# A change to a kernel

A Trainium2 kernel in raw Bass. Each change is traced through the code before it is run; then its result is given, and at the end why.

## The inputs

From the reference program:

~~~python
D_MODEL = 1024
BATCH = 1
SEQ = 512
DEPTH = 1
CTX_LEN = 256
GRID_W = 64
EPS = 1e-6
CHUNK = 128
A_GROUPS = 8
A_WIDTH = 1024
A_GROUP_DIM = A_WIDTH // A_GROUPS
N_HEADS = 16
N_KV_HEADS = 4
HEAD_DIM = 64
B_WIDTH = N_HEADS * HEAD_DIM
KV_WIDTH = N_KV_HEADS * HEAD_DIM
WINDOW = 128
BLOCK = 128
ROPE_BASE = 10000.0
N_EXPERTS = 16
CAPACITY_FACTOR = 2
D_EXPERT = 2048
OFF_U = 0
OFF_VA = OFF_U + A_WIDTH
OFF_Q = OFF_VA + A_WIDTH
OFF_K = OFF_Q + B_WIDTH
OFF_VB = OFF_K + KV_WIDTH
OFF_GATE = OFF_VB + KV_WIDTH
IN_COLS = OFF_GATE + 2 * D_MODEL
N_META = 16
N_DIR = 2
RWKV_HEADS = 8
RWKV_WIDTH = RWKV_HEADS * HEAD_DIM
DECAY_LORA = 64
ICL_LORA = 64
GATE_LORA = 160
LNX_EPS = 64e-5
ATTN_Q_HEADS = 8
ATTN_KV_HEADS = 2
ATTN_GROUP = ATTN_Q_HEADS // ATTN_KV_HEADS
ATTN_Q_WIDTH = ATTN_Q_HEADS * HEAD_DIM
ATTN_KV_WIDTH = ATTN_KV_HEADS * HEAD_DIM
Q_BLOCK = 128
ROPE_THETA = 10000.0
AXIS_DIM = HEAD_DIM // 2
AXIS_FREQS = AXIS_DIM // 2
D_FF = 4 * D_MODEL
NORM_EPS = 1e-6
def setup_inputs(seed=0):
    out = dict(first_inputs(seed))
    for name, value in second_inputs(seed + 1).items():
        if name != "x":
            out[name + "_2"] = value
    for name, value in third_inputs(seed + 2).items():
        if name != "x":
            out[name + "_3"] = value
    return out
def setup_inputs(seed=0):
    import zlib
    import numpy as np
    out = dict(_drawn_inputs(seed))
    spreads = {}
    factors = {'norm1_g': 2.829,
     'b_merge_gate': 8.0,
     'gmlp_ln_g': 4.497,
     'gmlp_ln_b': 8.0,
     'b_spatial': 8.0,
     'attn_sink': 64.0,
     'norm2_g': 3.139,
     'k_norm_g_2': 2.892,
     'pre_norm_3': 8.0,
     'post_norm_3': 8.0,
     'even_conv_b_3': 64.0,
     'ret_gn_3': 200.0,
     'q_a_norm_3': 8.0,
     'kv_a_norm_3': 8.0}
    for name, (base, spread) in spreads.items():
        noise = np.random.default_rng([zlib.crc32(name.encode()), seed]).standard_normal(out[name].shape)
        drawn = base * np.exp(spread * noise) if base else spread * noise
        out[name] = __import__('jax').numpy.asarray(drawn.astype(out[name].dtype))
    for name, factor in factors.items():
        out[name] = (out[name] * factor).astype(out[name].dtype)
    return out
~~~

## The kernel

This version passes the check below. Parts that the changes do not touch are left out, as marked.

~~~python
from contextlib import ExitStack, contextmanager
import numpy as np
import concourse.bass as bass
from concourse import mybir
ALU = mybir.AluOpType
ACT = mybir.ActivationFunctionType
AX = mybir.AxisListType
F32 = mybir.dt.float32
I32 = mybir.dt.int32
P = 128
D = 1024
KC = D // P
SEQ = 512
# ... lines 14 to 16 left out
SLOTS = 4
# ... lines 18 to 54 left out
    before = np.where(a[None] >= a[:, None], 0, neg)
    after = np.where(a[None] <= a[:, None], 0, neg)
# ... lines 57 to 60 left out
    before = [p < f, p > f]
# ... lines 62 to 84 left out
    at, where = 0, {}
# ... lines 86 to 97 left out
        self.sem, self.base, self.sent = sem, 0, 0
    def add(self, by):
        self.sent += by
        return by
    def at(self, n):
        return self.base + n
    def close(self):
        self.base += self.sent
        self.sent = 0
class Chain:
    def __init__(self, engine, count):
        self.engine, self.count = engine, count
    def __call__(self, ins):
        ins.then_inc(self.count.sem, self.count.add(1))
        self.engine.wait_ge(self.count.sem, self.count.at(self.count.sent))
# ... lines 113 to 119 left out
        self.slab = [self.slabs[:, i * self.slab_cols:(i + 1) * self.slab_cols] for i in range(7)]
# ... lines 121 to 126 left out
        self.small = sb("small", [P, 64])
        self.work = sb("work", [P, 2300])
        self.psum = ctx.enter_context(nc.psum_tensor("banks", [P, BANKS * 512], F32))
# ... lines 130 to 140 left out
        self.dve_step, self.act_step, self.pool_step = count("dve_step"), count("act_step"), count("pool_step")
# ... lines 142 to 165 left out
        self.tiles, self.named, self.issued, self.done = [], {}, 0, 0
# ... lines 167 to 170 left out
    def c(self, area, name, rows=slice(0, P)):
# ... lines 172 to 174 left out
    def col(self, name, i, rows=slice(0, P)):
        at = self.pcols[name] + i
        return self.param[rows, at:at + 1]
    def use_params(self, which, at=0):
        first = at
# ... lines 180 to 209 left out
        self.slot, self.turn, self.before, last, turns = [], [], [], {}, [0] * slots
# ... lines 211 to 245 left out
class DenseStage:
    def __init__(self, core, jobs, banks=range(BANKS), before=(), lanes=(), loads=(), pool_too=False):
        self.pool_too, self.later = pool_too, 0
        self.core, self.banks, self.before, self.lanes, self.loads = core, list(banks), before, lanes, loads
        self.ready = {}
        self.emptied = {"act": core.read_act, "dve": core.read_dve}
        self.work, self.units, self.first = [], [], {}
        count, full, nb = {"act": 0, "dve": 0}, 0, len(self.banks)
# ... lines 254 to 272 left out
    def after(self, name, i, other, j, by=1):
        self.ready[self.first[name] + i] = [lambda pe, k: self.wait_evicted(pe, other, j + by * k)]
    def wait_evicted(self, engine, name, i):
        unit = self.units[self.first[name] + i]
        sem = self.emptied[unit["by"]]
        engine.wait_ge(sem.sem, sem.at(unit["nth"]))
    def tensor(self, pe):
        core = self.core
        at = 0
        for group, gs in self.work:
            kcs = sum(kc for _, _, kc, _ in group)
            for n, kk0, kc, cw in group:
                core.weight_ready(pe, n)
                w = core.ring_tile(n)
                for i, u in enumerate(gs):
                    out = u["bank"][0:u["m"], 0:u["nn"]]
                    if kk0 == 0 and u["old"]:
                        freed = self.emptied[u["old"]["by"]]
                        pe.wait_ge(freed.sem, freed.at(u["old"]["nth"]))
# ... lines 292 to 304 left out
    def evictions(self, which, engine):
        core = self.core
        for group, gs in self.work:
            for t in range(len(group)):
                for u in gs:
                    if t == len(group) - 1:
# ... lines 311 to 315 left out
                            u["evict"](which, u["bank"][0:u["m"], 0:u["nn"]]).then_inc(self.emptied[which].sem, self.emptied[which].add(1))
                        if u["post"] and u["post"][0] == which:
# ... lines 318 to 323 stand in the diff
                pass
        later = self.later if name == "dve" else 0
        lanes = [(skip + later, (step for side in sides for step in side.steps(name, engine))) for skip, sides in self.lanes]
        for i, _ in enumerate(main):
            for skip, lane in lanes:
                if i >= skip:
                    next(lane, None)
        for _, lane in lanes:
            for _ in lane:
                pass
    def run(self):
        core = self.core
        with core.stage() as block:
            @block.tensor
            def _(pe):
                self.woven("pe", pe, self.tensor(pe))
            @block.sync
            def _(sp):
                for dst, src in self.loads:
                    sp.dma_start(dst, src).then_inc(core.loaded.sem, core.loaded.add(16))
                core.done = self.last_tile + 1
                core.issue_weights(sp, core.done)
                if self.transfers:
                    self.transfers(sp)
                if self.loads:
                    sp.wait_ge(core.loaded.sem, core.loaded.at(16 * len(self.loads)))
            @block.scalar
            def _(act):
                self.woven("act", act, self.evictions("act", act))
            @block.vector
            def _(dve):
                self.woven("dve", dve, self.evictions("dve", dve))
# ... lines 356 to 362 stand in the diff
    def pe(self, pe):
        return iter(())
    act = dve = pool = pe
    def ready(self, pe, k):
# ... lines 367 to 371 left out
            def _(sp):
                ahead(sp)
        @block.tensor
        def _(pe):
            for side in sides:
                for _ in side.steps("pe", pe):
                    pass
        @block.scalar
        def _(act):
            for side in sides:
                for _ in side.steps("act", act):
                    pass
        @block.vector
        def _(dve):
            for side in sides:
                for _ in side.steps("dve", dve):
                    pass
def units_of(x, tokens, read, by="act", post=None, first=0):
    def groups_for(c0, cw):
        for c in range(0, cw, P):
            m = min(P, cw - c)
            for t0, t1 in splits_of(tokens):
                ch = first + (c0 + c) // P
                yield (m, t1 - t0, lambda w, k, kk, c=c, m=m, t0=t0, t1=t1: (w[:, k, c:c + m], x(kk)[:, t0:t1]), by,
                       lambda eng, ps, ch=ch, t0=t0, t1=t1: read(eng, ps, ch, t0, t1),
                       post and (post[0], lambda eng, ch=ch, t0=t0, t1=t1: post[1](eng, ch, t0, t1)))
    return groups_for
# ... lines 399 to 402 left out
class Norm(Side):
    def __init__(self, core, sems, x, kc, tokens, squares, out, gain, n, eps=1e-6, shift=None, square=None, post=None, banks=(0, 2, 6),
                 keep=None, root_at=32):
        self.parted = False
        self.core, self.s, self.x, self.kc, self.tokens, self.squares, self.out = core, core.side[sems], x, kc, tokens, squares, out
        self.gain, self.n, self.eps, self.shift, self.square, self.post = gain, n, eps, shift, square, post
        self.wide = min(4, kc) if kc != 3 else 2
        bank = lambda i: core.psum[:, 512 * i:]
        self.part, self.sums, self.spread = bank(banks[0])[:, 0:tokens], bank(banks[1]), bank(banks[2])[:, 0:tokens]
# ... lines 412 to 414 left out
        sem = self.s["shifted" if self.shift else "chunk"]
# ... lines 416 to 425 left out
    def pe_sums(self, pe):
        core, s, mm, tokens = self.core, self.s, self.core.nc.tensor.matmul, self.tokens
        g, rows = self.wide, slice(0, 32 * self.wide)
# ... lines 429 to 438 left out
        pe.wait_ge(s["kept"].sem, s["kept"].at(1))
        for i, (t0, m) in enumerate(token_tiles(tokens)):
# ... lines 441 to 444 left out
        core, s, mm, tokens = self.core, self.s, self.core.nc.tensor.matmul, self.tokens
        if not self.parted:
            pe.wait_ge(s["inverse"].sem, s["inverse"].at(1))
        for i, (t0, m) in enumerate(token_tiles(tokens)):
# ... lines 449 to 453 left out
        core, s, nc, tokens = self.core, self.s, self.core.nc, self.tokens
# ... lines 455 to 458 left out
        rows = slice(0, 32 * self.wide)
        act.wait_ge(s["summed"].sem, s["summed"].at(1))
        nc.scalar.copy(self.keep[rows], self.part[rows]).then_inc(s["kept"].sem, s["kept"].add(1))
# ... lines 462 to 464 left out
        ins = root(core, self.root[:, 0:full], self.sums[:, 0:full], self.n, self.eps)
# ... lines 466 to 480 left out
        core, s, nc, tokens = self.core, self.s, self.core.nc, self.tokens
# ... lines 482 to 489 left out
        ins = nc.vector.reciprocal(self.root[:, 0:full], self.root[:, 0:full])
# ... lines 491 to 503 left out
                self.post(k).then_inc(s["step"].sem, s["step"].add(1))
# ... lines 505 to 543 left out
        self.pe, self.act, self.dve, self.ready = norm.pe_spread, norm.act_shift, norm.dve_scale, norm.ready
class TwoNorms(Side):
    def __init__(self, core, sems, x, squares, gain_squared, gain, out, keeps, root, meta=None):
        self.core, self.s, self.x, self.squares, self.gain_squared, self.gain, self.out = core, core.side[sems], x, squares, gain_squared, gain, out
        self.keeps, self.meta = keeps, meta
        self.part, self.sums, self.second = core.bank[0:2], core.bank[2], core.bank[3]
        self.first, self.both, self.spread_meta = core.bank[5], core.bank[7], core.bank[6][:, SEQ - META:SEQ]
# ... lines 551 to 554 left out
        core, s, mm = self.core, self.s, self.core.nc.tensor.matmul
# ... lines 556 to 567 left out
        for i, kept in enumerate(("kept", "shifted")):
# ... lines 569 to 581 left out
        core, s, nc = self.core, self.s, self.core.nc
        act.wait_ge(s["summed"].sem, s["summed"].at(1))
        nc.scalar.copy(self.keeps[0], self.part[0]).then_inc(s["kept"].sem, s["kept"].add(1))
# ... lines 585 to 593 left out
        step = Chain(dve, s["step"])
# ... lines 595 to 630 left out
        self.core, self.s, self.x, self.gain, self.out = core, core.side[sems], x, gain, out
# ... lines 632 to 636 left out
        core, s, mm, ident = self.core, self.s, self.core.nc.tensor.matmul, self.core.c("common", "ident")
# ... lines 638 to 650 left out
    def __init__(self, core, sems, x, chunks, tokens, squares, keep, sel, pick, per, n, eps, gain, out, banks, root, first=None,
                 after=None, scale=None, floor=None):
        self.after, self.scale, self.floor = after, scale, floor
        self.core, self.s, self.x, self.chunks, self.tokens, self.squares, self.keep = core, core.side[sems], x, chunks, tokens, squares, keep
# ... lines 655 to 657 left out
        self.part, self.sums, self.spread = bank(banks[0])[:, 0:tokens], bank(banks[1]), [bank(b)[:, 0:tokens] for b in banks[2:]]
        self.first = first
        tiles = token_tiles(tokens)
        self.col = lambda t, c: (t * chunks + c) * per
    def pe(self, pe):
        core, s, mm, tokens, per = self.core, self.s, self.core.nc.tensor.matmul, self.tokens, self.per
        for i, cs in enumerate(self.groups):
            if i:
                pe.wait_ge(s["kept"].sem, s["kept"].at(i))
# ... lines 667 to 673 left out
            pe.wait_ge(s["kept"].sem, s["kept"].at(i + 1))
# ... lines 675 to 696 left out
        core, s, nc, tokens = self.core, self.s, self.core.nc, self.tokens
# ... lines 698 to 706 left out
            nc.scalar.copy(self.keep[rows], self.part[rows]).then_inc(s["kept"].sem, s["kept"].add(1))
# ... lines 708 to 711 left out
        ins = root(core, self.root[:, 0:self.col(full, 0)], self.sums[:, 0:self.col(full, 0)], self.n, self.eps)
# ... lines 713 to 719 left out
        core, s, nc, tokens = self.core, self.s, self.core.nc, self.tokens
        for _ in self.groups:
# ... lines 722 to 842 left out
def token_groups(x, tokens, c, cw, read, by, c0=0):
    for t in range(0, tokens, P):
        m = min(P, tokens - t)
        yield (m, cw, lambda w, k, kk, t=t, m=m: (x[:, kk, t:t + m], w[:, k, c:c + cw]), by,
               lambda eng, ps, t=t // P: read(eng, ps, t, c0))
# ... lines 848 to 856 left out
def load(core, pairs):
    with core.stage() as block:
        @block.sync
        def _(sp):
            for dst, src in pairs:
                sp.dma_start(dst, src).then_inc(core.loaded.sem, core.loaded.add(16))
            core.issue_weights(sp, core.done)
            sp.wait_ge(core.loaded.sem, core.loaded.at(16 * len(pairs)))
class At:
    def __init__(self, tensor, at):
        self.tensor, self.at = tensor, at
# ... lines 868 to 874 stand in the diff
    stat = [core.small[:, 8 * i:8 * i + 8] for i in range(2)]
    one_pass = dv == 64
    s_ready, s_read, m_ready, e_ready, n_ready, t_ready, t_read, o_ready, o_read = (
        core.att[k] for k in ("s_ready", "s_read", "m_ready", "e_ready", "n_ready", "t_ready", "t_read", "o_ready", "o_read"))
    score = [core.psum[:, 1024 * h:1024 * (h + 1)] for h in range(2)]
    turned, result = core.psum[:, 4 * 512:7 * 512], core.bank[7]
# ... lines 881 to 886 stand in the diff
                m, heads = pairs[i][0], pairs[i][1]
                if i >= 1:
# ... lines 889 to 1229 left out
        def _(sp):
            for dst, src in pairs:
                sp.dma_start(dst, src).then_inc(core.loaded.sem, core.loaded.add(16))
            core.issue_weights(sp, 0)
            core.issue_weights(sp, 2)
            landed_at["context"] = at_context.at(at_context.add(16))
            sp.dma_start(ctx_x, dram["ctx"]).then_inc(at_context.sem, 16)
            landed_at["tables"] = at_tables.at(at_tables.add(16))
            sp.dma_start(core.area[:, 0:width], dram["first"]).then_inc(at_tables.sem, 16)
            core.done = 4
            core.issue_weights(sp, 4)
# ... lines 1241 to 1271 left out
        def _(act):
            def rows(i):
                act.wait_ge(core.weight_used.sem, i + 1)
                nc.scalar.copy(rows_a[:, i, :], core.bank[3 + i % 3][:, :]).then_inc(core.ada["rows"].sem, core.ada["rows"].add(1))
            loaded(act, 3)
            act.wait_ge(core.ada["cleared"].sem, core.ada["cleared"].at(1))
            nc.scalar.activation(silu_c[:, :, 0:2], cols("cc", 0, 16).rearrange("p (k j) -> p k j", j=2),
                                 ACT.Silu).then_inc(core.ada["silu"].sem, core.ada["silu"].add(1))
            of_x = norm_x.act_sums(act)
            next(of_x)
            next(of_x)
            for i in range(4):
                rows(i)
# ... lines 1285 to 1380 left out
        def _(dve):
            step = Chain(dve, core.dve_step)
            step(nc.vector.tensor_tensor(core.mod[:, 16:48, :], core.bank[5][:, 0:64].rearrange("p (j i) -> p j i", i=2),
                                         bada[:, 16:48].unsqueeze(2).broadcast_to([P, 32, 2]), ALU.add))
            nc.vector.scalar_tensor_tensor(out=core.gains[:, 16:24], in0=core.mod[:, 32:40, 0], scalar=1.0, in1=cols("g2", 0, 8),
                                           op0=ALU.add, op1=ALU.mult)
# ... lines 1387 to 1412 left out
    def gated(dve, p):
        return nc.vector.tensor_tensor(both(merged, p), raw[p % 2], both(ga, p), ALU.mult)
    def joined(dve, p):
        step(nc.vector.tensor_tensor(raw[p % 2], raw[p % 2], both(gb, p), ALU.mult))
        return nc.vector.tensor_tensor(both(merged, p), both(merged, p), raw[p % 2], ALU.add)
# ... lines 1418 to 1607 left out
        def _(sp):
            for dst, src in ahead_of:
                sp.dma_start(dst, src).then_inc(core.loaded.sem, core.loaded.add(16))
            core.done = n0 + EXPERTS * EXPERT_TILES
            core.issue_weights(sp, core.done)
            sp.wait_ge(core.loaded.sem, core.loaded.at(16 * len(ahead_of)))
# ... lines 1614 to 1770 left out
            def add(i):
                for ch in range(KC):
                    dve.wait_ge(moe["comb_full"].sem, moe["comb_full"].at(KC * i + ch + 1))
                    if i >= 1:
                        dve.wait_ge(moe["added"].sem, moe["added"].at(KC * (i - 1) + ch + 1))
                    nc.vector.scalar_tensor_tensor(out=x[:, ch, :], in0=CB[ch % 2][:, :], scalar=core.mod[:, 40 + ch, 0:1], in1=x[:, ch, :],
                                                   op0=ALU.mult, op1=ALU.add).then_inc(moe["added"].sem, moe["added"].add(1))
# ... lines 1778 to 1871 left out
def second_block(core):
# ... lines 1873 to 1986 left out
    outputs = HeadNorm(core, 3, y, 4, T, S5[:, 4:8], core.rstd[:, :], core.c("common", "halves32"), core.c("common", "pick8"), 2, 64, 64e-5,
                       lambda c: core.col("lnx_g", c), y, (3, 5, 6), small[:, 0:50],
                       first=lambda act, c: act.wait_ge(centred.s["chunk"].sem, centred.s["chunk"].at(c + 1)), after=gated_output)
# ... lines 1990 to 2002 left out
    turned.first = lambda pe, c: pe.wait_ge(normed.s["chunk"].sem, normed.s["chunk"].at(5))
    free, pair_of = Carve(spare[:, :, :].rearrange("p k c -> p (k c)")), lambda t, c: t[:, c:c + 2, :]
    scratch = Carve(core.work[:, T:])
    input_sums = [*(free(2 * T) for _ in range(3)), core.slab[2][:, 6 * T:8 * T]]
    in_halves = lambda k, a, b: H[:, 4 * k:4 * k + 4, a:b]
    q2 = SevenProducts(core, "q2", in_halves, T, input_sums, scratch, lambda p: pair_of(q, 2 * p), plain=False, sums_of="q2")
    sums_of_h = HalfSums(q2, core.dve_step, lambda dve: dve.wait_ge(again.s["chunk"].sem, again.s["chunk"].at(KC)))
    DenseStage(core, [("kv2", kv_groups)], banks=range(5), before=[again], lanes=[(0, [sums_of_h])]).run()
    def gate(name, to, i, **how):
# ... lines 2012 to 2015 left out
    for name, to, i in (("gb2", gb, 1), ("ga2", ga, 1), ("gb2", gb, 0), ("ga2", ga, 0)):
        scratch = Carve(core.work[:, T:])
        gates.append(gate(name, to, i, plain=False, sums_of=q2))
    for part in gates[2:]:
        part.place_free = lambda engine, p: engine.wait_ge(outputs.s["step"].sem, outputs.s["step"].at(2 * 4))
    SevenStage(core, [q2, *gates], banks=(0, 1, 2), lanes=[(0, [centred, outputs, normed, turned, Idle(2), other])]).run()
    pairs = []
    for j in range(4):
        kv = j // 2
        for t0 in range(0, T, P):
            mq = min(P, T - t0)
            heads = []
            for h in range(2):
                rows = slice(64 * h, 64 * h + 64)
                keys = k if h == kv else ks
                query = q[rows, j, t0:t0 + mq]
                segs = [([(query, keys[rows, 0, 0:SEQ])], 0, SEQ), ([(query, keys[rows, 0, SEQ:T])], SEQ, META)]
# ... lines 2033 to 2050 stand in the diff
        nc.scalar.activation(to, to, ACT.Relu).then_inc(core.act_step.sem, core.act_step.add(1))
        act.wait_ge(core.act_step.sem, core.act_step.at(core.act_step.sent))
        return nc.scalar.activation(to, to, ACT.Square)
# ... lines 2054 to 2058 left out
    normed = Norm(core, 0, X, KC, T, S3, H, lambda c: core.col("ffn_g", c), D)
    flat = Carve(spare[:, :, :].rearrange("p k c -> p (k c)"))
    normed_h = core.side[0]["chunk"]
    up = SevenProducts(core, "ff1", lambda k, a, b: H[:, 4 * k:4 * k + 4, a:b], T, core.slab[6], flat, lambda p: hidden[:, 2 * p:2 * p + 2, :],
                       relu_squared, ready=lambda dve: dve.wait_ge(normed_h.sem, normed_h.at(KC)))
    ring4 = spare[:, :, :].rearrange("p k c -> p (k c)")[:, 0:15 * T // 2].rearrange("p (k t) -> p k t", k=15)
    down = DeepProducts(core, "ff2", hidden, T, X, S6, H, ring4, core.rstd[:, 0:T // 2], Carve(core.work), up)
    SevenStage(core, [up, down], before=[normed], loads=loads, lanes=[(10, [Angles(core, 1, where, core.work[:, SEQ:2 * SEQ], len(loads))])]).run()
# ... lines 2067 to 2073 stand in the diff
        for part in parts:
            done = part.follow(done, uses, [core.bank[b] for b in banks])
# ... lines 2076 to 2081 stand in the diff
class SevenProducts:
# ... lines 2083 to 2089 stand in the diff
        self.next_sums, self.sums_made = None, False
        self.gate, self.late, self.hands_on, self.place_free = None, None, False, lambda engine, p: None
        self.ready = ready or (lambda dve: None)
        self.x_ready = x_ready or (lambda pe, k: None)
        self.halves = [(0, tokens // 2), (tokens // 2, tokens)]
        self.pairs = []
        for _, cw, group in core.named[name]:
# ... lines 2097 to 2099 left out
            for c in range(0, cw, 2 * wide):
                A = [[w[:, h * k:h * k + h, c + wide * i:c + wide * i + wide] for k in range(2)] for i in range(2)]
# ... lines 2102 to 2112 left out
    def sums_before(self, other):
        self.next_sums, other.sums_made = other, True
# ... lines 2115 to 2118 left out
    def gated(self, dve, p):
        if p < 0 and self.late:
            self.late.gated(dve, self.late.count + p)
        elif p >= 0:
            self.after(dve, "rows", p + 1)
            self.gate(dve, p)
# ... lines 2125 to 2139 left out
    def after(self, engine, name, n):
        s = self.core.seven[name]
        engine.wait_ge(s.sem, s.at(self.base[name] + n))
    def done(self, ins, name):
        s = self.core.seven[name]
        ins.then_inc(s.sem, s.add(1))
    def product_done(self, engine, p, which):
        n, _, final, _ = self.pairs[p]
        if which == 3 and final:
            engine.wait_ge(self.core.weight_used.sem, n + 1)
        else:
            before = sum(7 - pair[2] for pair in self.pairs[self.plain:p])
            self.after(engine, "product", before + self.ORDER.index(which) + 1)
    def pair_done(self, engine, p):
        if self.post:
            self.after(engine, "rows", p + 1)
        elif p < self.plain:
            self.after(engine, "plain_read", 4)
        else:
            self.after(engine, "out12", p - self.plain + 1)
# ... lines 2160 to 2225 left out
    def act(self, act):
        core, nc = self.core, self.core.nc
        if self.plain:
            for at, (i, j) in enumerate(((0, 0), (1, 0), (0, 1), (1, 1))):
                if self.pairs[0][2] and at == 3:
                    act.wait_ge(core.weight_used.sem, self.pairs[0][0] + 1)
# ... lines 2232 to 2263 left out
        if self.behind:
            for p in range(self.count - 2, self.count):
                self.after(act, "rows", p + 1)
                self.behind(act, p)
    def prepare(self, dve, p):
# ... lines 2269 to 2275 stand in the diff
        self.ready(dve)
        tt(T3, B[1][1], B[0][1], ALU.subtract)
        yield
# ... lines 2279 to 2283 left out
    def dve(self, dve):
        core, nc = self.core, self.core.nc
        tt = nc.vector.tensor_tensor
        if not self.sums_of and not self.sums_made:
# ... lines 2288 to 2294 stand in the diff
        for p in range(self.plain, self.count):
# ... lines 2296 to 2307 stand in the diff
                self.gated(dve, p - 2)
            self.place_free(dve, p)
# ... lines 2310 to 2314 left out
            self.after(dve, "u2", nth)
            self.done(tt(u3, bank(7), u2, ALU.add), "u3")
            self.after(dve, "u3", nth)
# ... lines 2318 to 2332 stand in the diff
            self.done(tt(self.to(p, 0, 1), bank(3), u2, ALU.add), "out12")
            next(next_sums, None)
# ... lines 2335 to 2342 left out
class DeepProducts:
    def __init__(self, core, name, x, tokens, out, T3, T2, T4, T4_last, scratch, up):
# ... lines 2345 to 2355 left out
        for q, (_, _, group) in enumerate(core.named[name]):
            for t, (tile, _, _, _) in enumerate(group):
                w = core.deep_tile(tile, 16)
                A = [[w[:, 8 * k:8 * k + 8, P * i:P * i + P] for k in range(2)] for i in range(2)]
# ... lines 2360 to 2366 left out
    def product_done(self, engine, i, which):
        if which == 3:
            engine.wait_ge(self.core.weight_used.sem, self.tiles[i][2] + 1)
        else:
            s = self.core.deep["product"]
            engine.wait_ge(s.sem, s.at(6 * i + self.order(i).index(which) + 1))
# ... lines 2373 to 2376 left out
    def pe(self, pe, before):
        core, s, mm = self.core, self.core.deep, self.core.nc.tensor.matmul
        after = lambda name, n: pe.wait_ge(s[name].sem, s[name].at(n))
# ... lines 2380 to 2491 left out
class Carve:
    def __init__(self, region):
        self.region, self.at = region, 0
    def __call__(self, n):
        self.at += n
        assert self.at <= self.region.shape[1]
        return self.region[:, self.at - n:self.at]
# ... lines 2499 to 2537 left out
    def col(self, name):
        return self.core.col(name, self.m)
TILE_STEPS = 13
LEVELS = (2, 4, 8, 16, 32)
TO_ACT, TO_DVE, ACT_READ, DVE_READ, MASKED = len(LEVELS) + 2, len(LEVELS) + 1, len(LEVELS) + 3, len(LEVELS) + 3, len(LEVELS) + 1
# ... lines 2543 to 2644 left out
    def pool(self, pool):
        w, p, nc, r, T = self.w, self.p, self.core.nc, self.core.rwkv, TOK2
        self.place_free("pool", pool)
        nc.gpsimd.memset(w.Vp[:, T:WIDE], 0.0)
        for d in range(2):
            ins = nc.gpsimd.memset(w.BK[:, d, :, T:WIDE], 0.0)
        ins.then_inc(r["padded"].sem, r["padded"].add(1))
        for _ in range(PRE_STEPS):
            yield
# ... lines 2654 to 2710 left out
def recurrence(core, pieces, streams, factors, ahead):
# ... lines 2712 to 2737 left out
    def tiles_done(engine, p):
        for st, n in zip(streams, plan.tiles[p]):
            if n == 0:
                continue
            engine.wait_ge(st.dve_read.sem, st.dve_read.at(DVE_READ * n))
# ... lines 2743 to 2745 left out
    def run(name, engine, tiles, scan):
        in_turn([*(tiles(st, plan.start[i], plan.jobs[i]) for i, st in enumerate(streams)),
                 in_rounds([(at, scan(p, w)) for p, (at, w) in enumerate(zip(scan_at, pieces))]),
                 in_rounds([(at, f.steps(name, engine)) for at, f in zip(pre_at, factors)])])
# ... lines 2750 to 2752 left out
    with core.stage() as block:
        @block.sync
        def _(sp):
            tiles_done(sp, 3)
            sp.wait_ge(r["states"].sem, r["states"].at(3 * LAST))
            ahead(sp)
        @block.tensor
        def _(pe):
# ... lines 2761 to 2780 left out
            def tiles(st, start, jobs):
                yield from idle_until(0, start)
                for i, parts in enumerate(jobs):
                    W, cs = P, range(2)
                    act_read = lambda n: pe.wait_ge(st.act_read.sem, st.act_read.at(ACT_READ * i + n))
                    dve_read = lambda n: pe.wait_ge(st.dve_read.sem, st.dve_read.at(DVE_READ * i + n))
# ... lines 2787 to 2815 left out
                    if last_piece(parts):
                        pe.wait_ge(r["ready"].sem, r["ready"].at(last_piece(parts)))
                    if i >= 1:
                        act_read(0)
                        dve_read(0)
                    products(2, "a", "b")
# ... lines 2822 to 2830 stand in the diff
                        act_read(2 + l)
                        if l < L - 1:
# ... lines 2833 to 2837 left out
                        if l < L - 1:
# ... lines 2839 to 2858 left out
                            if l in (2, 3):
                                if l == 2:
                                    pe.wait_ge(st.scaled.sem, st.scaled.at(2 * i + 1))
# ... lines 2862 to 2893 left out
        def _(act):
# ... lines 2895 to 2897 left out
            def tiles(st, start, jobs):
                yield from idle_until(0, start)
                for i, parts in enumerate(jobs):
# ... lines 2901 to 2903 left out
                    act.wait_ge(st.dve_read.sem, st.dve_read.at(DVE_READ * i + 1))
# ... lines 2905 to 3076 left out
class Angles(Side):
# ... lines 3078 to 3090 left out
    def dve(self, dve):
# ... lines 3092 to 3116 left out
        dve.wait_ge(self.s["step"].sem, self.s["step"].at(self.s["step"].sent))
# ... lines 3118 to 3120 left out
def third_block(core, out):
# ... lines 3122 to 3124 left out
    H, S2, S3, S4, S5, S6 = [s[:, :, 0:SEQ] for s in slabs[1:]]
    spare = core.ring[SLOTS - 1][:, :, :]
    c = lambda name: core.c("third", name)
    sin, cos = core.work[:, 1276:1788], core.work[:, 1788:2300]
    qk, R = S2, S2
    v = core.slab[3][:, 0:4 * D].rearrange("p (t c) -> p t c", t=4)
    norms = TwoNorms(core, 0, x, slabs[6][:, :, META:], core.gains[:, 0:8], core.gains[:, 8:16], H, [core.rstd[:, 0:SEQ], core.work[:, 0:SEQ]],
                     core.small[:, 32:48])
    two = lambda t, p: t[:, 2 * p:2 * p + 2, :]
    in_halves = lambda t: lambda k, a, b: t[:, 4 * k:4 * k + 4, a:b]
# ... lines 3135 to 3156 stand in the diff
    normed_h = norms.s["chunk"]
    scratch = Carve(flat[5])
    qk3 = SevenProducts(core, "qk3", in_halves(H), SEQ, flat[4], scratch, lambda p: two(qk, p), ready=lambda dve: dve.wait_ge(normed_h.sem, normed_h.at(KC)))
    cc = SevenProducts(core, "cc", in_halves(H), SEQ, flat[4], scratch, lambda p: two(u, p), plain=False, sums_of=qk3)
    rotated.first = lambda pe, c: qk3.pair_done(pe, c // 2)
    SevenStage(core, [qk3, cc], banks=range(5), before=[norms],
               lanes=[(1, [FirstNorm(norms, lambda k: core.col("final2", k))]), (16, [rotated])]).run()
# ... lines 3164 to 3174 stand in the diff
        nc.vector.tensor_tensor(two(conv, p), two(conv, p), two(u, p), ALU.mult).then_inc(gated.sem, gated.add(1))
    def gate_retention(dve, p):
        dve.wait_ge(normed.s["chunk"].sem, normed.s["chunk"].at(2 * p + 2))
        nc.vector.tensor_tensor(two(R, p), two(R, p), two(u, p), ALU.mult).then_inc(gated.sem, gated.add(1))
    def times_conv(dve, p):
        dve.wait_ge(gated.sem, gated.at(p + 1))
        return nc.vector.tensor_tensor(two(conv, p), two(conv, p), two(u, p), ALU.mult)
# ... lines 3182 to 3195 stand in the diff
        return Norm(core, 0, y, KC, SEQ, squares, y, lambda k: core.col("post", KC * i + k), D,
                    post=lambda k: nc.vector.tensor_tensor(x[:, k, :], x[:, k, :], y[:, k, :], ALU.add))
    SevenStage(core, [SevenProducts(core, "wo3", lambda k, a, b: (R, conv)[k][:, :, a:b], SEQ, core.slabs[:, 5 * core.slab_cols:], Carve(flat[1]),
# ... lines 3199 to 3201 left out
    pre.x_ready = lambda act, k: act.wait_ge(first.s["step"].sem, first.s["step"].at(k + 1))
    cq, ckv, kr, gate = S2[:, 0:3], S2[:, 3:5], S2[:, 5:6], spare
# ... lines 3204 to 3207 left out
    scratch = Carve(flat[5])
    latent = SevenProducts(core, "latent", in_halves(H), SEQ, flat[4], scratch, lambda p: two(S2, p),
                           ready=lambda dve: dve.wait_ge(normed_h.sem, normed_h.at(KC)))
# ... lines 3211 to 3218 left out
    def qb_groups(c0, cw):
        for h in range(2):
            yield (P, SEQ, lambda w, k, kk, at=P * h: (w[:, k, at:at + P], cq[:, kk, :]), "act",
                   lambda eng, ps, h=c0 // 192 + h: nc.scalar.copy(qn[:, h, :], ps))
# ... lines 3223 to 3232 left out
    turn.first = lambda pe, j: stage.wait_evicted(pe, "qb", 3 * j + 2)
# ... lines 3234 to 3251 left out
        def _(pe):
            for _ in last.pe(pe):
                pass
        @block.scalar
        def _(act):
            for _ in last.act(act):
                pass
        @block.vector
        def _(dve):
            for _ in last.dve(dve):
                pass
        @block.sync
        def _(sp):
            for k in range(KC):
                sp.wait_ge(last.s["step"].sem, last.s["step"].at(k + 1))
                sp.dma_start(out[:, k, :], x[:, k, :]).then_inc(core.stored.sem, core.stored.add(16))
            sp.wait_ge(core.stored.sem, core.stored.at(16 * KC))
# ... lines 3269 to 3420 left out
def kernel(**inputs):
# ... lines 3422 to 3425 left out
    dram = {k: nc.dram_tensor(f"in_{k}", a.shape, mybir.dt.from_np(a.dtype), kind="ExternalInput").ap() for k, a in arrays.items()}
# ... lines 3427 to 3430 left out
~~~

## The check

Each version is built for the chip and then run in the instruction-level simulator with its race detector on. The run must end, and the outputs must be finite and agree with the reference within bounds. A version can fail by a data race, a semaphore race, a deadlock, NaN or inf, wrong values, a read of memory that it has not written, or a refusal by the build. The simulator fills memory that was never written with NaN and refuses most reads of bytes that still belong to an earlier tile.

## Change 1, to the kernel above

~~~diff
--- before.py
+++ after.py
@@ -318,6 +318,8 @@
                             engine.wait_ge(self.emptied[u["by"]].sem, self.emptied[u["by"]].at(u["nth"]))
                             u["post"][1](engine)
                     yield
+    def of_pool(self, pool):
+        return self.units
     def woven(self, name, engine, main):
         for b in self.before:
             for _ in b.steps(name, engine):
@@ -356,7 +358,7 @@
             if self.pool_too:
                 @block.gpsimd
                 def _(pool):
-                    self.woven("pool", pool, self.units)
+                    self.woven("pool", pool, self.of_pool(pool))
 class Side:
     def steps(self, name, engine):
         return {"pe": self.pe, "act": self.act, "dve": self.dve, "pool": self.pool}[name](engine)
@@ -868,7 +870,7 @@
     def __getitem__(self, where):
         rows, cols = where
         return self.tensor[rows, cols.start - self.at:cols.stop - self.at]
-def attention(core, pairs, scale, rows, probs, dv, base=0, gate=None, rest=None):
+def attention(core, pairs, scale, rows, probs, dv, base=0, gate=None, rest=None, beside=None):
     nc, ident = core.nc, core.c("common", "ident")
     n, width = len(pairs), rows[0].shape[1] // 2
     row = [[r[:, h * width:(h + 1) * width] for h in range(2)] for r in rows]
@@ -881,6 +883,10 @@
     TAIL, R = 1024, 1280
     rest = probs if rest is None else [At(t, TAIL) for t in rest]
     with core.stage() as block:
+        if beside:
+            @block.gpsimd
+            def _(pool):
+                beside(pool)
         @block.tensor
         def _(pe):
             def scores(i):
@@ -2033,18 +2039,36 @@
                 blocks = [(v[0:min(P, T - b * P), b, kv * 64:kv * 64 + 64], min(P, T - b * P)) for b in range(5)]
                 heads.append((segs, 0, T, None, blocks, None))
             pairs.append((mq, heads, yb[:, j, t0:t0 + mq]))
+    in_spare = spare[:, :, :].rearrange("p k c -> p (k c)")
+    raw = [in_spare[:, 2 * T + 2 * T * i:4 * T + 2 * T * i].rearrange("p (k t) -> p k t", k=2) for i in range(2)]
+    to_raw = lambda p: raw[p % 2]
+    two_of = lambda t: lambda k, a, b: t[:, 2 * k:2 * k + 2, a:b]
+    pa = SevenProducts(core, "pa2", two_of(ya), T, core.slab[1][:, 0:4 * T], Carve(in_spare[:, 0:2 * T]), to_raw, lambda dve, p: None, "dve", plain=False,
+                       sums_of="the attention's stage", weights_by="pool")
+    def sums_of_ya(pool):
+        tt, step = nc.gpsimd.tensor_tensor, Chain(pool, core.pool_step)
+        B, (T1, T2, T3, T4) = pa.B, pa.T
+        tt(T3, B[1][1], B[0][1], ALU.subtract)
+        step(tt(T1, B[0][1], B[0][0], ALU.subtract))
+        step(tt(T2, B[1][1], T1, ALU.subtract))
+        step(tt(T4, B[1][0], T2, ALU.subtract))
     attention(core, pairs, 64 ** -0.5, [core.slab[3][:, 640 + 2 * T * i:640 + 2 * T * (i + 1)] for i in range(2)],
-              [core.slab[3][:, 640 + 4 * T:640 + 4 * T + 1408], core.slab[5][:, 4 * T:4 * T + 1408]], 64)
-    def joined(eng, ps, ch, t0, t1):
-        nc.vector.tensor_tensor(gb[:, ch, t0:t1], ps, gb[:, ch, t0:t1], ALU.mult).then_inc(core.dve_step.sem, core.dve_step.add(1))
-        nc.vector.wait_ge(core.dve_step.sem, core.dve_step.at(core.dve_step.sent))
-        return nc.vector.tensor_tensor(ga[:, ch, t0:t1], ga[:, ch, t0:t1], gb[:, ch, t0:t1], ALU.add)
-    gated = lambda eng, ps, ch, t0, t1: nc.vector.tensor_tensor(ga[:, ch, t0:t1], ps, ga[:, ch, t0:t1], ALU.mult)
-    DenseStage(core, [("pa2", units_of(lambda kk: ya[:, kk, :], T, gated, "dve")), ("pb2", units_of(lambda kk: yb[:, kk, :], T, joined, "dve"))]).run()
-    raw = [pair_of(S2, 2 * i) for i in range(2)]
+              [core.slab[3][:, 640 + 4 * T:640 + 4 * T + 1408], core.slab[5][:, 4 * T:4 * T + 1408]], 64, beside=lambda pool: sums_of_ya(pool))
+    step = Chain(nc.vector, core.dve_step)
+    def gated(dve, p):
+        return nc.vector.tensor_tensor(pair_of(ga, 2 * p), raw[p % 2], pair_of(ga, 2 * p), ALU.mult)
+    def joined(dve, p):
+        step(nc.vector.tensor_tensor(raw[p % 2], raw[p % 2], pair_of(gb, 2 * p), ALU.mult))
+        return nc.vector.tensor_tensor(pair_of(ga, 2 * p), pair_of(ga, 2 * p), raw[p % 2], ALU.add)
+    pb = SevenProducts(core, "pb2", two_of(yb), T, core.slab[1][:, 4 * T:8 * T], Carve(core.slab[2][:, 4 * T:]), to_raw, joined, "dve", plain=False,
+                       weights_by="pool")
+    pa.sums_before(pb)
     added = lambda dve, p: nc.vector.tensor_tensor(pair_of(X, 2 * p), raw[p % 2], pair_of(X, 2 * p), ALU.add)
-    SevenStage(core, [SevenProducts(core, "wo2", lambda k, a, b: ga[:, 4 * k:4 * k + 4, a:b], T, core.slab[5], Carve(core.slab[6]), lambda p: raw[p % 2],
-                                    added, "dve", behind=lambda act, p: nc.scalar.activation(pair_of(S3, 2 * p), pair_of(X, 2 * p), ACT.Square))]).run()
+    wo = SevenProducts(core, "wo2", lambda k, a, b: ga[:, 4 * k:4 * k + 4, a:b], T, core.slab[5], Carve(in_spare[:, 0:2 * T]), to_raw,
+                       added, "dve", ready=lambda dve: pb.pair_done(dve, 3), x_ready=lambda pe, k: pb.pair_done(pe, k // 2),
+                       behind=lambda act, p: nc.scalar.activation(pair_of(S3, 2 * p), pair_of(X, 2 * p), ACT.Square))
+    pa.post = gated
+    SevenStage(core, [pa, pb, wo], pool_too=True).run()
     hidden = core.slabs[:, 2 * core.slab_cols:6 * core.slab_cols].rearrange("p (k t) -> p k t", k=4 * KC)
     def relu_squared(act, p):
         to = hidden[:, 2 * p:2 * p + 2, :]
@@ -2067,7 +2091,6 @@
 class SevenStage(DenseStage):
     def __init__(self, core, parts, before=(), lanes=(), loads=(), banks=range(BANKS), pool_too=False):
         self.core, self.parts, self.before, self.lanes, self.loads, self.pool_too = core, parts, before, lanes, loads, pool_too
-        self.units = range(sum(4 * part.count for part in parts)) if pool_too else ()
         self.last_tile = parts[-1].last_tile
         self.transfers, self.later = None, 1
         uses, done = [], {}
@@ -2076,6 +2099,9 @@
     def tensor(self, pe):
         for i, part in enumerate(self.parts):
             yield from part.pe(pe, self.before if i == 0 else ())
+    def of_pool(self, pool):
+        for part in self.parts:
+            yield from part.pool(pool)
     def evictions(self, which, engine):
         for part in self.parts:
             yield from part.act(engine) if which == "act" else part.dve(engine)
@@ -2083,7 +2109,8 @@
     ORDER = (4, 1, 6, 7, 2, 5, 3)
     READ = {4: "held", 1: "copied", 6: "u2", 7: "u3", 2: "out11", 5: "out22", 3: "out12"}
     def __init__(self, core, name, x, tokens, sums, scratch, out, post=None, by="act", ready=None, x_ready=None, plain=True, behind=None, sums_of=None,
-                 rows=False, scaled=None):
+                 rows=False, scaled=None, weights_by="dve"):
+        self.weights_by = weights_by
         self.core, self.name, self.out, self.post, self.by, self.plain = core, name, out, post, by, int(plain)
         self.behind, self.sums_of, self.rows, self.scaled = behind, sums_of, rows, scaled
         wide = 2 * P if rows else P
@@ -2269,7 +2296,25 @@
         n, first, _, A = self.pairs[p]
         if first or p == self.plain:
             self.core.weight_ready(dve, n)
-        self.done(self.core.nc.vector.tensor_tensor(A[1][0], A[0][0], A[1][0], ALU.subtract), "third")
+        self.done(dve.tensor_tensor(A[1][0], A[0][0], A[1][0], ALU.subtract), "third")
+    def weights_for(self, engine, p, which):
+        A, nth, tt = self.pairs[p][3], p - self.plain + 1, engine.tensor_tensor
+        self.product_done(engine, p, which)
+        if which == 4:
+            self.after(engine, "third", nth)
+            self.done(tt(A[1][1], A[1][1], A[1][0], ALU.subtract), "second")
+        if which == 1:
+            self.after(engine, "second", nth)
+            self.done(tt(A[0][0], A[1][1], A[0][0], ALU.add), "first")
+        if which == 2:
+            self.done(tt(A[0][1], A[0][1], A[1][1], ALU.subtract), "fourth")
+    def pool(self, pool):
+        for p in range(self.plain, self.count):
+            if self.weights_by == "pool":
+                self.prepare(pool, p)
+                for which in (4, 1, 2):
+                    self.weights_for(pool, p, which)
+            yield
     def make_sums(self, dve):
         tt, step = self.core.nc.vector.tensor_tensor, Chain(dve, self.core.seven["step"])
         B, (T1, T2, T3, T4) = self.B, self.T
@@ -2288,7 +2333,8 @@
             for _ in self.make_sums(dve):
                 pass
         next_sums = self.next_sums.make_sums(dve) if self.next_sums else iter(())
-        if self.count > self.plain:
+        by_dve = self.weights_by == "dve"
+        if self.count > self.plain and by_dve:
             self.prepare(dve, self.plain)
         for _ in range(4 * self.plain):
             yield
@@ -2296,12 +2342,9 @@
             A, nth = self.pairs[p][3], p - self.plain + 1
             s1, u2, u3 = self.s1[p % 2], self.u2, self.u3
             bank = lambda which: self.bank[p, which]
-            self.product_done(dve, p, 4)
-            self.after(dve, "third", nth)
-            self.done(tt(A[1][1], A[1][1], A[1][0], ALU.subtract), "second")
-            self.product_done(dve, p, 1)
-            self.after(dve, "second", nth)
-            self.done(tt(A[0][0], A[1][1], A[0][0], ALU.add), "first")
+            if by_dve:
+                self.weights_for(dve, p, 4)
+                self.weights_for(dve, p, 1)
             if self.post and self.by == "dve" and p:
                 self.finish(dve, p - 1)
             if self.gate or self.late and p < 2:
@@ -2318,15 +2361,17 @@
             self.after(dve, "held", nth)
             self.done(tt(self.to(p, 1, 0), self.to(p, 1, 0), u3, ALU.add), "out21")
             yield
-            self.product_done(dve, p, 2)
-            self.done(tt(A[0][1], A[0][1], A[1][1], ALU.subtract), "fourth")
+            if by_dve:
+                self.weights_for(dve, p, 2)
+            else:
+                self.product_done(dve, p, 2)
             self.done(tt(self.to(p, 0, 0), bank(2), s1, ALU.add), "out11")
             self.product_done(dve, p, 5)
             tt(u2, bank(5), u2, ALU.add)
             self.done(tt(self.to(p, 1, 1), bank(5), u3, ALU.add), "out22")
             next(next_sums, None)
             yield
-            if p + 1 < self.count:
+            if p + 1 < self.count and by_dve:
                 self.prepare(dve, p + 1)
             self.product_done(dve, p, 3)
             self.after(dve, "out22", nth)
@@ -2822,9 +2867,9 @@
                     with_both(0, lambda h, c, d: st.AB[half[c], h, 0:2 * P].rearrange("p (j d t) -> p j d t", j=2, d=2)[:, :, d, :])
                     products(3, "b", "a", away).then_inc(st.to_act.sem, st.to_act.add(1))
                     yield
-                    dve_read(2)
                     act_read(1)
                     with_both(1, lambda h, c, d: st.of_keys[half[c], h ^ c, :, 64 * d:64 * d + 64])
+                    dve_read(2)
                     crossing(448, 64, 64, st.M, st.D, home, away).then_inc(st.to_act.sem, st.to_act.add(1))
                     yield
                     for l in range(L):
@@ -3135,22 +3180,15 @@
     flat = [t[:, :] for t in core.slab]
     u, conv = S6, spare
     conv_done, tap = core.dve_step, (lambda j, k: core.col("conv_w", j * KC + k))
-    def convolve(dve, k, t0, t1):
-        step = Chain(dve, conv_done)
-        step(nc.vector.tensor_scalar(conv[:, k, :], u[:, k, :], tap(2, k), core.col("conv_b", k), ALU.mult, ALU.add))
-        for j, back in ((1, 1), (0, 2)):
-            step(nc.vector.scalar_tensor_tensor(out=conv[:, k, back:], in0=u[:, k, 0:SEQ - back], scalar=tap(j, k), in1=conv[:, k, back:],
-                                                op0=ALU.mult, op1=ALU.add))
     def into_conv(dve, p):
         step = Chain(dve, conv_done)
         step(nc.vector.tensor_tensor(two(u, p), two(conv, p), two(u, p), ALU.mult))
         for k in (2 * p, 2 * p + 1):
-            if k < KC - 1:
-                step(nc.vector.tensor_scalar(conv[:, k, :], u[:, k, :], tap(2, k), core.col("conv_b", k), ALU.mult, ALU.add))
-                step(nc.vector.scalar_tensor_tensor(out=conv[:, k, 1:], in0=u[:, k, 0:SEQ - 1], scalar=tap(1, k), in1=conv[:, k, 1:],
-                                                    op0=ALU.mult, op1=ALU.add))
-                ins = nc.vector.scalar_tensor_tensor(out=conv[:, k, 2:], in0=u[:, k, 0:SEQ - 2], scalar=tap(0, k), in1=conv[:, k, 2:],
-                                                     op0=ALU.mult, op1=ALU.add)
+            step(nc.vector.tensor_scalar(conv[:, k, :], u[:, k, :], tap(2, k), core.col("conv_b", k), ALU.mult, ALU.add))
+            step(nc.vector.scalar_tensor_tensor(out=conv[:, k, 1:], in0=u[:, k, 0:SEQ - 1], scalar=tap(1, k), in1=conv[:, k, 1:],
+                                                op0=ALU.mult, op1=ALU.add))
+            ins = nc.vector.scalar_tensor_tensor(out=conv[:, k, 2:], in0=u[:, k, 0:SEQ - 2], scalar=tap(0, k), in1=conv[:, k, 2:],
+                                                 op0=ALU.mult, op1=ALU.add)
         return ins
     rotated = Rope(core, 2, qk, KC, SEQ, core.c("common", "rot32"), cos, sin, (6, 7), core.work[:, 0:512])
     kept = Retention(core, lambda pe: v3.pair_done(pe, 1), qk[:, 0:4], qk[:, 4:8], v, R)
@@ -3164,11 +3202,10 @@
     scratch = Carve(flat[5][:, 2 * SEQ:])
     v3 = SevenProducts(core, "v3", in_halves(H), SEQ, flat[4], scratch, lambda p: v[:, :, 4 * P * p:4 * P * (p + 1)], plain=False, sums_of=qk3, rows=True)
     cx = SevenProducts(core, "cx", in_halves(H), SEQ, flat[4], Carve(flat[5][:, 2 * SEQ:]), lambda p: two(conv, p), into_conv, "dve", plain=False, sums_of=qk3)
-    SevenStage(core, [v3, cx], banks=(0, 1, 2), lanes=[(6, [kept])]).run()
     normed = HeadNorm(core, 1, R, KC, SEQ, S3, flat[5][:, 0:SEQ], core.c("common", "ones")[:, 0:32], core.c("common", "pick4"), 1, P, 1e-6,
-                      lambda k: core.col("gn", k), R, (3, 4, 5, 6), core.small[:, 0:32])
+                      lambda k: core.col("gn", k), R, (3, 4, 5, 6), core.small[:, 0:32], first=kept.all_taken)
     gated = core.side[5]["step"]
-    scratch = Carve(flat[5][:, SEQ:])
+    scratch = Carve(flat[5][:, 4 * SEQ:])
     def silu(act, p):
         return nc.scalar.activation(two(u, p), two(u, p), ACT.Silu)
     def gate_conv(dve, p):
@@ -3182,14 +3219,14 @@
     own = lambda p: two(u, p)
     gconv = SevenProducts(core, "gconv", in_halves(H), SEQ, flat[4], scratch, own, silu, plain=False, sums_of=qk3)
     gret = SevenProducts(core, "gret", in_halves(H), SEQ, flat[4], scratch, own, silu, plain=False, sums_of=qk3)
-    cb = SevenProducts(core, "cb", in_halves(H), SEQ, flat[4], Carve(flat[5][:, SEQ:]), own, times_conv, "dve", plain=False, sums_of=qk3)
-    gconv.place_free = lambda engine, p: convolve(engine, KC - 1, 0, SEQ) if engine is nc.vector and p == 0 else None
+    cb = SevenProducts(core, "cb", in_halves(H), SEQ, flat[4], Carve(flat[5][:, 2 * SEQ:]), own, times_conv, "dve", plain=False, sums_of=qk3)
+    gconv.place_free = lambda engine, p: cx.pair_done(engine, p)
     gconv.gate_with(gate_conv)
     gret.gate_with(gate_retention, gconv)
     cb.gate_with(None, gret)
     for i, part in enumerate((gret, cb)):
         part.place_free = lambda engine, p, i=i: engine.wait_ge(gated.sem, gated.at(4 * i + p + 1))
-    SevenStage(core, [gconv, gret, cb], banks=(0, 1, 2, 7), lanes=[(2, [normed])]).run()
+    SevenStage(core, [v3, cx, gconv, gret, cb], banks=(0, 1, 2), lanes=[(6, [kept, normed])]).run()
     def square_of(y, squares):
         return lambda act, p: nc.scalar.activation(two(squares, p), two(y, p), ACT.Square)
     def added(y, squares, i):
~~~

### Trace

1. Hunks in order:
 - `of_pool` returns `self.units`, and `woven("pool", ...)` uses it.
 - `attention` gains `beside`, a gpsimd body.
 - Second block: `DenseStage` pa2/pb2 is replaced by `pa`, `pb`, `wo` in one `SevenStage`. It uses slab 1 (sums), slab 2 from 4T, slab 5, and `in_spare` 0:6T. Pool makes the weights for `pa` and `pb`.
 - `SevenStage.of_pool` replaces the counter `units`.
 - `weights_by`, `weights_for` and `pool` are added. The DVE's weight writes become conditional.
 - Recurrence: `dve_read(2)` moves below `with_both(1, ...)`.
 - Third block: `convolve` goes, and `into_conv` covers k = 7. `v3, cx, gconv, gret, cb` form one stage on banks 0-2 with the lane `[kept, normed]`. Scratch moves within `flat[5]`.

2. Pool loop. A DenseStage still iterates `self.units`. A SevenStage now yields `count - plain` times per part instead of `4 * count`. Does a lane lose steps? `woven` ends with `for _, lane in lanes: for _ in lane: pass`, so all steps are still issued. `[up, down]` contains a `DeepProducts` with no printed `pool`, but that call does not set `pool_too`, so `of_pool` is not called there. Closed.

3. `sums_of_ya`. `T3` is unchained. `T1` is chained, `T2` reads `T1` after a wait, and `T4` reads `T2` after a wait. The Trainium skill's GPSIMD page warns that successive Pool instructions are no barrier between cores. Here each consumer of a Pool result waits, and `T3` is not read by Pool. Its reader is PE in the next stage. The waits at the stage end stand in left-out lines. All operands are SBUF, which Pool may touch. `ya` is an operand of the old pa2 products after attention, and `attention`'s outputs are `yb`, so it does not write `ya`. The four sums take T columns each: two chunks by T/2. They fill `slab[1][:, 0:4T]`, and `pb` takes 4T:8T. Nothing printed in attention's arguments names slab 1.

4. Pool weights, p = 0 of `pa`. `prepare` waits for the tile and writes `A[1][0]` ("third"). After product 4 and "third" it writes `A[1][1]` ("second"). After product 1 and "second" it writes `A[0][0]` ("first"). After product 2 it writes `A[0][1]` from `A[1][1]` ("fourth"), whose producer was already waited on. The operations and their waits match the deleted DVE lines. Each Pool RAW has a semaphore wait.
 For p = 1, Pool prepares right after "fourth" of p = 0, earlier than the DVE did. It writes `A[1][0]` of another pair, waiting with `weight_ready` when `first` is set. If the pair shares a tile, the columns differ by `c`. No overlap.

5. Does the DVE lose a needed wait? It no longer waits for products 4 and 1. It keeps `product_done(dve, p, 2)` before reading bank 2, and `product_done(dve, p, 5)` before bank 5. `after(dve, "held", nth)` orders the addition to `to(p, 1, 0)`. Order 4, 1, 6, 7, 2 on PE completes in program order, so later counts cover 4 and 1. The lines for products 6 and 7 are left out. They wait on u2 and u3 by name, and product 7 reads come later than 4 and 1. Closed on the printed part.

6. Semaphore race: "third" to "fourth" are incremented by Pool for `pa` and `pb` and by DVE for `wo`. Can a `wo` increment come before a last `pb` increment? DVE reaches `wo.prepare` after `pb`'s final `product_done(dve, p, 3)`. Product 3 is last in ORDER and follows the four modified weights. Thus Pool's last increments precede DVE's first. Closed, with PE's own waits left out.

7. Data of the merged stage.
 - `pa.post = gated` is set before `run`, and the placeholder made `post` truthy in the constructor.
 - `gated` p writes `ga` from `raw[p % 2]`. `joined` p multiplies `raw` by `gb`, waits through `step`, then adds to `ga`. The earlier write of `ga` is on the same DVE with semaphore waits between.
 - `wo` makes its sums after `ready` waits `pb.pair_done(dve, 3)`, which waits "rows" 4. PE waits `pb.pair_done(pe, k // 2)`: chunks 0..7 give pairs 0..3.
 - `wo`'s scratch reuses `pa`'s 0:2T after all of `pb`. `raw` ends at 6T = 3168 columns for T = 528. The earlier carve of the same spare already held 3 × 2T = 6T. The scratch holds four T/2 pieces, 2T in all. No space problem.
 - ACT's wait for a free `raw` slot between parts is in left-out lines.

8. Recurrence. Does `with_both(1, ...)` need `dve_read(2)`? Its printed operand is `st.of_keys`. `crossing` reads `st.M` and `st.D`, and it stands after the moved wait. `act_read(1)` still precedes `with_both`. Whether its PSUM target is still being read by the DVE's second read stands in left-out lines. This stays open, with no printed conflict.

9. Third block, conv. `into_conv` p = 3 now does k = 6 and 7, so the removed `convolve(…, 7, …)` and its place in `gconv.place_free` are both covered. The shift of two reads columns of the same chunk only.
 `gconv` writes `u` pair p. `place_free` waits `cx.pair_done(engine, p)`, that is "rows" p + 1, signalled after the last conv instruction of pair p. DVE makes that wait too, so `gate_conv`'s read of `conv` at p + 2 follows it. WAR on `u` and RAW on `conv` close.
 "rows" is incremented by DVE in `cx` and by ACT in `gconv`. The first `silu` needs `gconv`'s DVE outputs, which lie behind `cx`'s finish on the DVE queue. Ordered.

10. Scratch in `flat[5]`, S = 512. Keep is 0:S. `v3` is at 2S:6S (with `rows=True` its pieces are twice as wide), `cx` and `cb` are at 2S:4S; `gconv` 4S:6S, `gret` 6S:8S = 4096 of 4224 columns (8 × 528). It fits, and adjacent parts after `cx` do not share. `cb` reuses `cx`'s area three parts later. `cx` and `v3` share as before.

11. `normed` beside `kept`. Its squares go to S3, the slab of `v`, and its banks 3-6 are outside 0-2. Could it overwrite `v`, or banks `kept` still reads? `first=kept.all_taken` gates it. `first` in the `HeadNorm` of the second block is called as (act, c), so the squares' writer is gated, and PE's sums need those squares. `all_taken` is not defined in the diff, and the Retention class is left out, so its body cannot be traced.

12. Deadlock: `gate_retention` on DVE waits for `normed`'s chunk 2p + 2, whose DVE steps come from a lane of the same queue. At four yields a pair, `v3` (2 pairs) gives 8, `cx` 16 and `gconv` 16, and `gated(dve, 0)` comes in `gret` at p = 2: about 48 yields. The lane starts at 6 + 1, so about 41 steps exist for `kept` plus `normed` up to chunk 2. Before, `normed` alone had 24 yields less 3, about 21 steps. That leaves about 20 for `kept`, which had 24 - 7 = 17 in its old stage and then drained. The step count of `Retention` is left out, so a hang is possible but not shown.

13. Weighing. No printed line gives a certain fault. The open risks are the lane's step count (D) first, then the moved `dve_read(2)` (B) and unseen buffer ownership (B). The riskiest new access is `gconv` writing `u` while `cx` still convolves from it, closed by `gconv.place_free = lambda engine, p: cx.pair_done(engine, p)`. The forecast is that the version passes.

Verdict before the run: it passes the check (chance of passing: 69 in 100).

### Result

The version failed with a data race.

~~~text
RaceCondition: Single-core race (core 0)
WRITE(ring3) without proper synchronization with prior op READ(ring3) which is DVE instruction #1839, but this WRITE is only synchronized with DVE instructions through #1838.
Prior Instruction I-18837 : DVE TensorTensor wait:S[of_this_stage3]>=43 out=[dt.float32@slabs_set+19008:[[29568, 128], [1, 1056]]] in=[dt.float32@ring3_set+1056:[[4096, 128], [1, 1056]], dt.float32@slabs_set+19008:[[29568, 128], [1, 1056]]] op=AluOpType.mult  update:S[of_this_stage16]++1
Current Instruction I-18723 : ACT TensorCopy wait:S[of_this_stage0]>=311 out=[dt.float32@ring3_set+1584:[[4096, 128], [1, 264]]] in=[dt.float32@banks_set+2048:[[4096, 128], [1, 264]]]  update:S[of_this_stage15]++1
~~~

## Trying a fix

The prior instruction is a DVE multiply. It reads `ring3+1056`, 1056 columns, which is `raw[0]` with T = 528. It also reads and writes `slabs+19008` = 4 × 4224 + 4T, pair 2 of `ga`: `gated(dve, 2)` of `pa`. The current one is ACT's copy from bank 4 into `ring3+1584`, 264 columns: chunk 1, first half, of `raw[0]`. It is likely `pb`'s held product for p = 0. ACT is synchronized through DVE #1838 only, one short of #1839. The change gave `pa` and `pb` the same `to_raw` in one stage, but `pb` has no `place_free`. Its pairs 0 and 1 must be ordered after `pa`'s pairs 2 and 3, for each writing engine, and `place_free` is a place for that. `wo` needs no such line: its `x_ready` covers all four pairs of `pb` on PE.

~~~diff
--- before.py
+++ after.py
@@ -2063,4 +2063,5 @@
     pb = SevenProducts(core, "pb2", two_of(yb), T, core.slab[1][:, 4 * T:8 * T], Carve(core.slab[2][:, 4 * T:]), to_raw, joined, "dve", plain=False,
                        weights_by="pool")
+    pb.place_free = lambda engine, p: pa.pair_done(engine, p + 2) if p < 2 else None
     pa.sums_before(pb)
     added = lambda dve, p: nc.vector.tensor_tensor(pair_of(X, 2 * p), raw[p % 2], pair_of(X, 2 * p), ALU.add)
~~~

`pa.pair_done(engine, p + 2)` waits for "rows" 3 and 4 of `pa`, the last readers of `raw[0]` and `raw[1]`. No space or count changes. DVE waits only on `pa` increments that likely precede `pb` in its queue, so a deadlock is unlikely. The patch rests on ACT calling `place_free` before its copy, in left-out lines, as the `gconv` version with its test for `nc.vector` suggests. The third block's merged stage may still hide a second fault. Chance of passing: 66 in 100.

The patched version passed the check.

The failing run shows the missing order for `pb`'s first pair; by the printed code the second pair, which takes `raw[1]` over from `pa`'s pair 3, has the same gap. The pass bears out that `place_free` orders ACT's copy, which the try took from left-out lines. The patched version was not run on a chip. The patch cures the fault. It gives up only the overlap of `pb`'s first writes of `raw` with `pa`'s last reads. The third block's merged stage, left as a risk, passed in the same run.

## Why change 1 failed

The deciding rule comes from the message and the Trainium skill's architecture page: engines run in parallel and only semaphores order them. A chip could therefore overwrite `raw[0]` before `gated` reads it; not run.

Before the change, pa2 and pb2 ran in a `DenseStage` whose evictions multiplied straight out of PSUM, so there was no `raw` slot between them to hand over. `weights_by="pool"` likely exposed the gap. In a part whose weights DVE makes, DVE writes "fourth" of p = 3 after `finish(dve, 2)`, so later products would probably carry that order to ACT.

The trace in hindsight. Step 7 went wrong. It traced `raw[p % 2]` inside DVE and then wrote "ACT's wait for a free `raw` slot between parts is in left-out lines", and step 13 still forecast a pass. The printed code gave the test: `self.place_free` starts as `lambda engine, p: None`, and the change assigns none to `pb`. Elsewhere some parts that reuse a place do get one, as `gates[2:]`, `gret` and `cb` do, and step 9 itself leaned on `gconv.place_free`. Comparing `pb` with `wo`, which has `x_ready`, would have shown the bare part.

Step 5 checked only that DVE's own accesses stay ordered without its weight writes. It did not ask what order DVE's "fourth" gives PE and ACT in a part whose weights DVE makes. Step 13 ranked a hang above the race, and it named `gconv`'s write of `u` as the riskiest new access, where the access that failed was `pb`'s write of `raw[0]`. The possible hang of step 12 and the moved `dve_read(2)` of step 8 are also in the patched version, which passed with both.

To carry over. When consecutive parts of one stage are given the same rotating output slots, check that each part's first writes of a slot are ordered after the previous part's last reads of it, by the writing engine's own wait or by one that reaches it through another engine, as `wo`'s `x_ready` on PE does. When weight writes move off an engine, list the orders those writes gave to other engines.
